# A change to a kernel

A Trainium2 kernel in Tile. Each change is traced through the code before it is run; then its result is given, and at the end why.

## The inputs

From the reference program:

~~~python
D_MODEL = 1024
BATCH = 1
SEQ = 512
DEPTH = 1
RET_HEADS = 4
RET_HEAD_DIM = 128
ATT_HEADS = 4
ATT_HEAD_DIM = 128
IDX_HEADS = 8
IDX_DIM = 64
RET_WIDTH = RET_HEADS * RET_HEAD_DIM
ATT_WIDTH = ATT_HEADS * ATT_HEAD_DIM
MIX_WIDTH = RET_WIDTH + ATT_WIDTH
FFN_HIDDEN = -(-(8 * D_MODEL) // (3 * 256)) * 256
TOPK_MAX = 256
ROPE_THETA = 10000.0
RET_CHUNK = 128
IDX_BLOCK = 128
ATT_BLOCK = 32
LN_EPS = 1e-5
DEEPNORM_ALPHA = (2.0 * DEPTH) ** 0.25
DEEPNORM_BETA = (8.0 * DEPTH) ** -0.25
IN_SIZES = (RET_WIDTH, RET_WIDTH, RET_WIDTH, RET_WIDTH,
            ATT_WIDTH, ATT_WIDTH, ATT_WIDTH,
            IDX_HEADS * IDX_DIM, IDX_DIM, IDX_HEADS)
IN_COLS = sum(IN_SIZES)
IN_SPLITS = tuple(int(s) for s in np.cumsum(IN_SIZES)[:-1])
kernel_name = "hybrid_retention_dsa_deepnorm"
_drawn_inputs = setup_inputs
def setup_inputs(seed: int = 0) -> dict:
    key = jax.random.key(seed)
    ks = jax.random.split(key, 12)
    f32 = jnp.float32
    x = jax.random.normal(ks[0], (BATCH, SEQ, D_MODEL), f32)
    start = jax.random.randint(ks[1], (BATCH, 1), 0, 4096, dtype=jnp.int32)
    positions = (start + jnp.arange(SEQ, dtype=jnp.int32)[None, :]).astype(jnp.int32)
    w_in = jax.random.normal(ks[2], (DEPTH, D_MODEL, IN_COLS), f32) * D_MODEL ** -0.5
    ret_gn_gain = 1.0 + 0.02 * jax.random.normal(ks[3], (DEPTH, RET_WIDTH), f32)
    w_out = jax.random.normal(ks[4], (DEPTH, MIX_WIDTH, D_MODEL), f32) * (MIX_WIDTH ** -0.5 * DEEPNORM_BETA)
    ln_mix_gain = 1.0 + 0.02 * jax.random.normal(ks[5], (DEPTH, D_MODEL), f32)
    ln_mix_bias = 0.02 * jax.random.normal(ks[6], (DEPTH, D_MODEL), f32)
    w_gate_up = jax.random.normal(ks[7], (DEPTH, D_MODEL, 2 * FFN_HIDDEN), f32) * D_MODEL ** -0.5
    w_down = jax.random.normal(ks[8], (DEPTH, FFN_HIDDEN, D_MODEL), f32) * (FFN_HIDDEN ** -0.5 * DEEPNORM_BETA)
    ln_ffn_gain = 1.0 + 0.02 * jax.random.normal(ks[9], (DEPTH, D_MODEL), f32)
    ln_ffn_bias = 0.02 * jax.random.normal(ks[10], (DEPTH, D_MODEL), f32)
    return {"x": x, "positions": positions, "w_in": w_in, "ret_gn_gain": ret_gn_gain,
            "w_out": w_out, "ln_mix_gain": ln_mix_gain, "ln_mix_bias": ln_mix_bias,
            "w_gate_up": w_gate_up, "w_down": w_down,
            "ln_ffn_gain": ln_ffn_gain, "ln_ffn_bias": ln_ffn_bias}
def setup_inputs(seed=0):
    import zlib
    import numpy as np
    out = dict(_drawn_inputs(seed))
    spreads = {}
    factors = {}
    for name, (base, spread) in spreads.items():
        noise = np.random.default_rng([zlib.crc32(name.encode()), seed]).standard_normal(out[name].shape)
        drawn = base * np.exp(spread * noise) if base else spread * noise
        out[name] = __import__('jax').numpy.asarray(drawn.astype(out[name].dtype))
    for name, factor in factors.items():
        out[name] = (out[name] * factor).astype(out[name].dtype)
    return out
~~~

## The kernel

This version passes the check below. Lines that stand in the diff are not repeated here, as marked.

~~~python
import math
from contextlib import ExitStack
import numpy as np
import concourse.bass as bass
import concourse.tile as tile
from concourse import mybir
from concourse._compat import with_exitstack
F32 = mybir.dt.float32
F32R = mybir.dt.float32r
I32 = mybir.dt.int32
AF = mybir.ActivationFunctionType
ALU = mybir.AluOpType
P = 128
S = 512
D = 1024
KT = D // P
NB = S // P
FH = 2816
NF = FH // P
HEADS = 4
IH = 8
TOPK = 128
EPS = 1e-5
ALPHA = 2.0 ** 0.25
ATT_SCALE = 128.0 ** -0.5
IDX_SCALE = (64.0 ** -0.5) * float(np.float32(8.0 ** -0.5))
MASKED = -3.0e38
TAKEN = -3.4e38
TAKEN_EDGE = -3.35e38
NEG = -1.0e30
MAGIC = 12582912.0
TWO_PI = 2.0 * math.pi
BIG = TWO_PI * 4096.0
def _parts(value, cuts):
    out, rest = [], value
    for c in cuts:
        q = math.floor(rest / 2.0 ** c) * 2.0 ** c
        out.append(q)
        rest -= q
    return out, rest
BIG_PARTS, BIG_REST = _parts(BIG, (8, 1, -6, -13, -20))
PI_PARTS, PI_REST = _parts(TWO_PI, (-9, -21))
BIG_TAIL = BIG - BIG_PARTS[0] - BIG_PARTS[1] - BIG_PARTS[2]
@with_exitstack
def hybrid_layer_kernel(ctx: ExitStack, tc: tile.TileContext, xT, x, pos, w0, wf, wt, wo,
                        wgu, wd, gng, lmg, lmb, lfg, lfb, ident_d, cols_d, masks_d, decay_d, out):
    nc = tc.nc
# ... lines 48 to 63 stand in the diff
    def mm3(acc, lh, ll, rh, rl, first, last):
# ... lines 65 to 131 stand in the diff
        n = slice(lo, S)
        V.tensor_tensor(t1[:, n], src[:, n], ct[:, n], op=ALU.mult)
        V.tensor_tensor(t2[0:64, n], src[64:128, n], st[64:128, n], op=ALU.mult)
        V.tensor_tensor(t2[64:128, n], src[0:64, n], st[0:64, n], op=ALU.mult)
# ... lines 136 to 219 stand in the diff
            if h == 0:
                V.tensor_scalar(acc[:, :n], rl[:, :n], wcol, 0.0, op0=ALU.mult, op1=ALU.add)
            else:
# ... lines 223 to 232 stand in the diff
            V.match_replace(out=a, in_to_replace=m8, in_values=a, imm_value=TAKEN)
            yield
        V.tensor_scalar(a, a, TAKEN_EDGE, NEG, op0=ALU.is_gt, op1=ALU.mult)
        yield
# ... lines 237 to 295 stand in the diff
        mv = sp.tile([P, 4, 2], F32, tag="mv", name="mv")
        for h in range(HEADS):
            V.bn_stats(st[:, h], rt[b][:, h * P:(h + 1) * P])
        for h in range(HEADS):
            V.bn_aggr(mv[:, h], st[:, h])
        r = rstd_of(mv[:, :, 1], 4)
        z = tmp("rz")
# ... lines 303 to 323 stand in the diff
                               op0=ALU.add, op1=ALU.max, accum_out=mx[:, 0:1])
        V.tensor_scalar(mx[:, 1:2], mx[:, 0:1], -ATT_SCALE, None, op0=ALU.mult)
        e = tmp("ae")
        A.activation(e[:, :n], st[:, :n], AF.Exp, scale=ATT_SCALE, bias=mx[:, 1:2], accum_out=mx[:, 2:3])
        V.reciprocal(mx[:, 3:4], mx[:, 2:3])
        p = tmp("ap")
        V.tensor_scalar(p[:, :n], e[:, :n], mx[:, 3:4], None, op0=ALU.mult)
# ... lines 331 to 337 stand in the diff
        pts = tmp("apts")
        A.copy(pts[:, :n], pt[:, :n])
# ... lines 340 to 369 stand in the diff
            cs = slice(i * S, i * S + S)
            V.scalar_tensor_tensor(y[:, cs], in0=y[:, cs], scalar=ALPHA, in1=halves[i], op0=ALU.mult, op1=ALU.add)
            V.bn_stats(st[:, i], y[:, cs])
        V.bn_aggr(mv, st)
# ... lines 374 to 474 stand in the diff
    cols[:, 0] = np.concatenate([inv, inv])
    cols[:64, 1] = 1.0
    cols[64:, 1] = -1.0
    cols[:, 2] = np.float32(math.pi / 2)
    q = np.arange(P)[:, None]
    k = np.arange(P)[None, :]
    masks = np.zeros((P, 2, P), np.float32)
    masks[:, 0] = np.where(k <= q, 0.0, MASKED)
    masks[:, 1] = np.where(k <= q, 0.0, NEG)
    i = np.arange(S)[None, :]
    j = np.arange(P)[:, None]
    decay = np.zeros((P, HEADS, S), np.float32)
    for h in range(HEADS):
        g = 1.0 - 2.0 ** (-5.0 - h)
        decay[:, h] = np.where(i >= j, g ** np.maximum(i - j, 0) * 128.0 ** -0.5, 0.0)
    return np.eye(P, dtype=np.float32), cols, masks, decay
def _layout(x, positions, w_in, ret_gn_gain, w_out, ln_mix_gain, ln_mix_bias, w_gate_up, w_down,
            ln_ffn_gain, ln_ffn_bias):
    x2 = x[0]
    w = w_in[0]
    rq, rk, rv, rg, aq, ak, av = (w[:, 512 * i:512 * i + 512] for i in range(7))
    iq, ik, iw = w[:, 3584:4096], w[:, 4096:4160], w[:, 4160:4168]
    w0 = np.zeros((D, 640), w.dtype)
    w0[:, 0:32] = ik[:, :32]
    w0[:, 32:40] = iw
    w0[:, 64:96] = ik[:, 32:]
    w0[:, 128:] = iq.reshape(D, 4, 2, 2, 32).transpose(0, 1, 3, 2, 4).reshape(D, 512)
    wf = np.stack([ak, aq, rk, rq]).reshape(4, KT, P, 2, 2, P).transpose(0, 3, 2, 4, 1, 5).reshape(8, P, 2, KT * P)
    wt = np.stack([av, rv, rg]).reshape(3, 2, 4, P, 512).transpose(0, 1, 3, 2, 4)
    wo = w_out[0].reshape(4, 2, P, D).transpose(0, 2, 1, 3)
    wgu = w_gate_up[0].reshape(KT, P, 2, NF, P).transpose(3, 1, 2, 0, 4).reshape(NF, P, 2, KT * P)
    wd = w_down[0].reshape(NF // 2, 2, P, D).transpose(0, 2, 1, 3)
    return [("xT", x2.T.reshape(KT, P, S)), ("x", x2), ("pos", positions[0]), ("w0", w0.reshape(KT, P, 640)),
            ("wf", wf), ("wt", wt), ("wo", wo), ("wgu", wgu), ("wd", wd), ("gng", ret_gn_gain[0]),
            ("lmg", ln_mix_gain[0]), ("lmb", ln_mix_bias[0]), ("lfg", ln_ffn_gain[0]), ("lfb", ln_ffn_bias[0])]
def kernel(**inputs):
    import concourse.bacc as _bacc
    from concourse.bass_utils import run_bass_kernel_spmd as _run
    named = _layout(**{k: np.asarray(v) for k, v in inputs.items()})
    named += list(zip(("ident", "cols", "masks", "decay"), _constants()))
    nc = _bacc.Bacc("TRN2", target_bir_lowering=False, num_devices=1)
    arrays, args = {}, []
    for name, a in named:
        a = np.ascontiguousarray(a)
        arrays[f"in_{name}_dram"] = a
        args.append(nc.dram_tensor(f"in_{name}_dram", a.shape, mybir.dt.from_np(a.dtype), kind="ExternalInput").ap())
    args.append(nc.dram_tensor("out_0_dram", (S, D), F32, kind="ExternalOutput").ap())
    with tile.TileContext(nc) as tc:
        hybrid_layer_kernel(tc, *args)
    r = _run(nc, [arrays], core_ids=[0])
    return r.results[0]["out_0_dram"].reshape(1, S, D)
~~~

## The check

Each version is built for the chip and then run in the instruction-level simulator with its race detector on. The run must end, and the outputs must be finite and agree with the reference within bounds. A version can fail by a data race, a semaphore race, a deadlock, NaN or inf, wrong values, a read of memory that it has not written, or a refusal by the build. The simulator fills memory that was never written with NaN and refuses most reads of bytes that still belong to an earlier tile. Tile gives a tile its slot at its first write; tiles of one tag take their slots in the order in which the code first writes them, while other ready work may be reordered; a deadlock over slots is found when the kernel is built.

## Change 1, to the kernel above

~~~diff
--- before.py
+++ after.py
@@ -48,16 +48,22 @@
     V, A, G, T = nc.vector, nc.scalar, nc.gpsimd, nc.tensor
     const = ctx.enter_context(tc.tile_pool(name="const", bufs=1))
     big = ctx.enter_context(tc.tile_pool(name="big", bufs=1))
-    wp = ctx.enter_context(tc.tile_pool(name="wp", bufs=2))
-    tp = ctx.enter_context(tc.tile_pool(name="tp", bufs=10))
+    wp = ctx.enter_context(tc.tile_pool(name="wp", bufs=3))
+    tp = ctx.enter_context(tc.tile_pool(name="tp", bufs=14))
     sp = ctx.enter_context(tc.tile_pool(name="sp", bufs=6))
-    psp = ctx.enter_context(tc.tile_pool(name="psp", bufs=8, space=bass.MemoryType.PSUM))
-    def ps(name):
-        return psp.tile([P, 512], F32, tag="ps", name=name)
-    def tmp(name):
-        return tp.tile([P, 512], F32, tag="t", name=name)
+    psp = ctx.enter_context(tc.tile_pool(name="psp", bufs=4, space=bass.MemoryType.PSUM))
+    def psd(name):
+        return psp.tile([P, 512], F32, tag="d", name=name)
+    def psu(name):
+        return psp.tile([P, 512], F32, tag="u", name=name)
+    def tmp(name, dt=F32):
+        return tp.tile([P, 512], dt, tag="t", name=name)
+    def unit(tag, name, dt=F32):
+        return big.tile([P, 4, S], dt, tag=tag, name=name)
     def dma(dst, src):
         nc.sync.dma_start(dst, src)
+    def row(v, n):
+        return bass.AP(tensor=v.tensor, offset=v.offset, ap=[[0, P], [1, n]])
     def split(eng_lo, hi, lo, src):
         A.copy(hi, src)
         eng_lo.tensor_tensor(lo, src, hi.bitcast(F32), op=ALU.subtract)
@@ -65,67 +71,79 @@
         T.matmul(acc, lhsT=lh, rhs=rh, start=first, stop=False)
         T.matmul(acc, lhsT=lh, rhs=rl, start=False, stop=False)
         T.matmul(acc, lhsT=ll, rhs=rh, start=False, stop=last)
-    xh = big.tile([P, KT, S], F32R, tag="xh", name="xh")
-    xl = big.tile([P, KT, S], F32R, tag="xl", name="xl")
+    xh2 = [unit(f"X{i}", f"xh{i}", F32R) for i in range(2)]
+    xl2 = [unit(f"X{2 + i}", f"xl{i}", F32R) for i in range(2)]
+    xh = [xh2[kt // 4][:, kt % 4] for kt in range(KT)]
+    xl = [xl2[kt // 4][:, kt % 4] for kt in range(KT)]
     cols = const.tile([P, 4], F32, name="cols")
     pos_i = tp.tile([P, S], I32, tag="t", name="pos_i")
     w0r, xr = [], []
     for kt in range(KT):
         r = wp.tile([P, 640], F32, tag="raw", name=f"w0r{kt}")
         q = tmp(f"xr{kt}")
-        dma(q, xT[kt])
+        nc.scalar.dma_start(q, xT[kt]) if kt == 0 else dma(q, xT[kt])
         dma(r, w0[kt])
         w0r.append(r)
         xr.append(q)
-        if kt == 0:
+        if kt == 1:
             dma(cols, cols_d)
-            dma(pos_i, bass.AP(tensor=pos.tensor, offset=pos.offset, ap=[[0, P], [1, S]]))
+            dma(pos_i, row(pos, S))
     ident = const.tile([P, P], F32, name="ident")
     masks = const.tile([P, 2, P], F32, name="masks")
     dma(ident, ident_d)
     dma(masks, masks_d)
-    ang = tmp("ang")
-    rr = tmp("rr")
-    hh = tmp("hh")
-    kk = tmp("kk")
-    V.tensor_copy(rr, pos_i)
-    V.tensor_scalar(ang, rr, cols[:, 0:1], None, op0=ALU.mult)
-    V.tensor_scalar(hh, ang, 1.0 / BIG, MAGIC, op0=ALU.mult, op1=ALU.add)
-    V.tensor_scalar(hh, hh, MAGIC, None, op0=ALU.subtract)
-    def sub_mul(dst, mult, const_, src):
-        V.scalar_tensor_tensor(dst, in0=mult, scalar=-const_, in1=src, op0=ALU.mult, op1=ALU.add)
-    for c in BIG_PARTS[:3]:
-        sub_mul(ang, hh, c, ang)
-    sub_mul(rr, hh, BIG_TAIL, ang)
-    V.tensor_scalar(kk, rr, 1.0 / TWO_PI, MAGIC, op0=ALU.mult, op1=ALU.add)
-    V.tensor_scalar(kk, kk, MAGIC, None, op0=ALU.subtract)
-    sub_mul(ang, kk, PI_PARTS[0], ang)
-    sub_mul(ang, hh, BIG_PARTS[3], ang)
-    sub_mul(ang, hh, BIG_PARTS[4], ang)
-    sub_mul(ang, kk, PI_PARTS[1], ang)
-    sub_mul(ang, hh, BIG_REST, ang)
-    sub_mul(ang, kk, PI_REST, ang)
-    V.tensor_scalar(kk, ang, 1.0 / TWO_PI, MAGIC, op0=ALU.mult, op1=ALU.add)
-    V.tensor_scalar(kk, kk, MAGIC, None, op0=ALU.subtract)
-    sub_mul(ang, kk, TWO_PI, ang)
-    tables = big.tile([P, 4, S], F32, tag="decay", name="tables")
+    tables = unit("s7", "tables")
     CT, ST, CI, SI = (tables[:, i] for i in range(4))
-    A.activation(ST, ang, AF.Sin, scale=cols[:, 1:2])
-    A.activation(rr, ang, AF.Abs)
-    A.activation(CT, rr, AF.Sin, scale=-1.0, bias=cols[:, 2:3])
-    for q in range(4):
-        dma(CI[32 * q:32 * q + 32], CT[0:64:2])
-        dma(SI[32 * q:32 * q + 32], ST[64 * (q // 2):64 * (q // 2) + 64:2])
-    acc0 = [ps(f"acc0_{i}") for i in range(5)]
+    def rotary_tables():
+        ang = tmp("ang")
+        rr = tmp("rr")
+        hh = tmp("hh")
+        kk = tmp("kk")
+        V.tensor_copy(rr, pos_i)
+        V.tensor_scalar(ang, rr, cols[:, 0:1], None, op0=ALU.mult)
+        V.tensor_scalar(hh, ang, 1.0 / BIG, MAGIC, op0=ALU.mult, op1=ALU.add)
+        V.tensor_scalar(hh, hh, MAGIC, None, op0=ALU.subtract)
+        def sub_mul(dst, mult, const_, src):
+            V.scalar_tensor_tensor(dst, in0=mult, scalar=-const_, in1=src, op0=ALU.mult, op1=ALU.add)
+        for c in BIG_PARTS[:3]:
+            sub_mul(ang, hh, c, ang)
+        sub_mul(rr, hh, BIG_TAIL, ang)
+        V.tensor_scalar(kk, rr, 1.0 / TWO_PI, MAGIC, op0=ALU.mult, op1=ALU.add)
+        V.tensor_scalar(kk, kk, MAGIC, None, op0=ALU.subtract)
+        sub_mul(ang, kk, PI_PARTS[0], ang)
+        sub_mul(ang, hh, BIG_PARTS[3], ang)
+        sub_mul(ang, hh, BIG_PARTS[4], ang)
+        sub_mul(ang, kk, PI_PARTS[1], ang)
+        sub_mul(ang, hh, BIG_REST, ang)
+        sub_mul(ang, kk, PI_REST, ang)
+        V.tensor_scalar(kk, ang, 1.0 / TWO_PI, MAGIC, op0=ALU.mult, op1=ALU.add)
+        V.tensor_scalar(kk, kk, MAGIC, None, op0=ALU.subtract)
+        sub_mul(ang, kk, TWO_PI, ang)
+        A.activation(ST, ang, AF.Sin, scale=cols[:, 1:2])
+        A.activation(rr, ang, AF.Abs)
+        A.activation(CT, rr, AF.Sin, scale=-1.0, bias=cols[:, 2:3])
+        for q in range(4):
+            dma(CI[32 * q:32 * q + 32], CT[0:64:2])
+            dma(SI[32 * q:32 * q + 32], ST[64 * (q // 2):64 * (q // 2) + 64:2])
+    acc0 = [psd(f"acc0_{i}") for i in range(4)] + [psu("acc0_4")]
     for kt in range(KT):
         wh = wp.tile([P, 640], F32R, tag="wh", name=f"w0h{kt}")
         wl = wp.tile([P, 640], F32R, tag="wl", name=f"w0l{kt}")
-        split(G, xh[:, kt], xl[:, kt], xr[kt])
-        split(V, wh, wl, w0r[kt])
-        for i in range(5):
-            o = 0 if i == 0 else P
-            c = slice(i * P, i * P + P)
-            mm3(acc0[i][:, o:], wh[:, c], wl[:, c], xh[:, kt, o:], xl[:, kt, o:], kt == 0, kt == KT - 1)
+        if kt == 0:
+            V.tensor_copy(wh, w0r[kt])
+            A.copy(xh[kt], xr[kt])
+            V.tensor_tensor(wl, w0r[kt], wh.bitcast(F32), op=ALU.subtract)
+            G.tensor_tensor(xl[kt], xr[kt], xh[kt].bitcast(F32), op=ALU.subtract)
+        else:
+            split(V if kt % 2 else G, xh[kt], xl[kt], xr[kt])
+            split(V, wh, wl, w0r[kt])
+        if kt == 1:
+            rotary_tables()
+        for p, (a, b) in enumerate(((wh, xh), (wl, xh), (wh, xl))):
+            for i in range(5):
+                o = 0 if i == 0 else P
+                T.matmul(acc0[i][:, o:], lhsT=a[:, i * P:i * P + P], rhs=b[kt][:, o:],
+                         start=(kt == 0 and p == 0), stop=(kt == KT - 1 and p == 2))
     def rope(dst, src, ct, st, lo=0):
         t1 = tmp("rt1")
         t2 = tmp("rt2")
@@ -136,84 +154,102 @@
         if dst is not None:
             G.tensor_tensor(dst, t1[:, n], t2[:, n], op=ALU.add)
         return t1, t2
-    ik2 = big.tile([P, 2, S], F32, tag="gb", name="ik2")
-    ik = [ik2[:, i] for i in range(2)]
-    G.memset(ik2, 0.0)
-    iqT = big.tile([P, 4, S - P], F32, tag="v2", name="iqT")
+    M = S - P
+    qa = big.tile([P, 4, M], F32R, tag="s4", name="qa")
+    qb = big.tile([P, 4, M], F32R, tag="s5", name="qb")
+    ql = big.tile([P, 4, M], F32R, tag="s6", name="ql")
+    kk3 = big.tile([P, 3, S], F32R, tag="s8", name="kk3")
+    kh, kl = kk3[:, 0], (kk3[:, 1], kk3[:, 2])
     iwr = tmp("iwr")
-    A.activation(iwr, acc0[0], AF.Copy, scale=IDX_SCALE)
-    t1, t2 = rope(None, acc0[0], CI, SI)
-    for i in range(2):
-        for half in (0, 64):
-            G.tensor_tensor(ik[i][half + 32 * i:half + 32 * i + 32], t1[half:half + 32], t2[half:half + 32], op=ALU.add)
-    for i in range(4):
-        rope(iqT[:, i], acc0[1 + i], CI, SI, P)
-    iwp = ps("iwp")
-    for j in range(1, NB):
-        T.transpose(iwp[:, j * P:(j + 1) * P], iwr[:, j * P:(j + 1) * P], ident)
     iw = const.tile([P, NB, IH], F32, name="iw")
-    A.copy(iw[:, 1:], iwp.rearrange("p (j c) -> p j c", c=P)[:, 1:, 32:32 + IH])
-    def load_w(src, name, shape):
-        r = wp.tile(shape, F32, tag="raw", name=f"{name}r")
+    def index_rope():
+        G.memset(kk3[:, 1:].bitcast(F32), 0.0)
+        A.activation(iwr, acc0[0], AF.Copy, scale=IDX_SCALE)
+        t1, t2 = rope(None, acc0[0], CI, SI)
+        ks = tmp("ks")
+        G.tensor_tensor(ks, t1, t2, op=ALU.add)
+        for b in (0, 64):
+            for i in range(2):
+                d = slice(b + 32 * i, b + 32 * i + 32)
+                s = slice(b, b + 32)
+                A.copy(kh[d], ks[s])
+            V.tensor_tensor(kl[0][s], ks[s], kh[s].bitcast(F32), op=ALU.subtract)
+            V.tensor_tensor(kl[1][d], ks[s], kh[s].bitcast(F32), op=ALU.subtract)
+        yield
+        for i in range(4):
+            qs = tmp("qs")
+            rope(qs[:, P:], acc0[1 + i], CI, SI, P)
+            A.copy(qa[:, i], qs[:, P:])
+            A.copy(qb[:, i], qs[:, P:])
+            G.tensor_tensor(ql[:, i], qs[:, P:], qa[:, i].bitcast(F32), op=ALU.subtract)
+            yield
+        dma(qa[32:64].bitcast(F32), ql[0:32].bitcast(F32))
+        dma(qa[96:128].bitcast(F32), ql[64:96].bitcast(F32))
+        dma(qb[0:32].bitcast(F32), ql[32:64].bitcast(F32))
+        dma(qb[64:96].bitcast(F32), ql[96:128].bitcast(F32))
+        iwp = psu("iwp")
+        for j in range(1, NB):
+            T.transpose(iwp[:, j * P:(j + 1) * P], iwr[:, j * P:(j + 1) * P], ident)
+        A.copy(iw[:, 1:], iwp.rearrange("p (j c) -> p j c", c=P)[:, 1:, 32:32 + IH])
+        yield
+    def load_w(src, name):
+        r = wp.tile([P, 2, 1024], F32, tag="raw", name=f"{name}r")
         dma(r, src)
         return r
-    lo_turn = [0]
-    def split_w(r, name, shape, pool_every=2):
-        h = wp.tile(shape, F32R, tag="wh", name=f"{name}h")
-        l = wp.tile(shape, F32R, tag="wl", name=f"{name}l")
-        for i in range(shape[1]):
-            lo_turn[0] += 1
-            eng = G if pool_every and lo_turn[0] % pool_every == 0 else V
-            split(eng, h[:, i], l[:, i], r[:, i])
+    def split_w(eng, r, name):
+        h = wp.tile([P, 1024], F32R, tag="wh", name=f"{name}h")
+        l = wp.tile([P, 1024], F32R, tag="wl", name=f"{name}l")
+        split(eng, h, l, r)
         return h, l
-    akT = big.tile([P, HEADS, S], F32, tag="q0", name="akT")
-    aqT = big.tile([P, HEADS, S], F32, tag="q1", name="aqT")
-    rkT = big.tile([P, HEADS, S], F32, tag="q2", name="rkT")
-    rqT = big.tile([P, HEADS, S], F32, tag="q3", name="rqT")
-    av = big.tile([P, NB, S], F32, tag="v0", name="av")
-    rv = big.tile([P, NB, S], F32, tag="v1", name="rv")
+    akT = unit("s0", "akT")
+    aqT = unit("s1", "aqT")
+    rkT = unit("s2", "rkT")
+    rqT = unit("s3", "rqT")
+    feats = [akT, aqT, rkT, rqT]
     gnb = const.tile([P, S], F32, name="gnb")
-    dma(gnb, bass.AP(tensor=gng.tensor, offset=gng.offset, ap=[[0, P], [1, S]]))
-    feats = [akT, aqT, rkT, rqT]
+    dma(gnb, row(gng, S))
     def proj_feature(c):
-        r = load_w(wf[c], f"wf{c}", [P, 2, KT * P])
-        h, l = split_w(r, f"wf{c}", [P, 2, KT * P])
-        dst = feats[c // 2]
+        r = load_w(wf[c], f"wf{c}")
         for i in range(2):
-            acc = ps(f"pf{c}_{i}")
+            h, l = split_w(G, r[:, i], f"wf{c}_{i}")
+            acc = psd(f"pf{c}_{i}")
             for kt in range(KT):
                 cs = slice(kt * P, kt * P + P)
-                mm3(acc, h[:, i, cs], l[:, i, cs], xh[:, kt], xl[:, kt], kt == 0, kt == KT - 1)
-            rope(dst[:, 2 * (c % 2) + i], acc, CT, ST)
+                mm3(acc, h[:, cs], l[:, cs], xh[kt], xl[kt], kt == 0, kt == KT - 1)
+            rope(feats[c // 2][:, 2 * (c % 2) + i], acc, CT, ST)
             yield
-    grg = [None]
+    tok = {}
     def proj_token(g):
-        hs = []
-        for c in range(2):
-            r = load_w(wt[g, c], f"wt{g}_{c}", [P, 4, S])
-            hs.append(split_w(r, f"wt{g}_{c}", [P, 4, S]))
-        if g == 2:
-            grg[0] = big.tile([P, NB, S], F32, tag="v2", name="grg")
-        for b in range(NB):
-            acc = ps(f"pt{g}_{b}")
-            bs = slice(b * P, b * P + P)
-            for kt in range(KT):
-                h, l = hs[kt // 4]
-                mm3(acc, xh[:, kt, bs], xl[:, kt, bs], h[:, kt % 4], l[:, kt % 4], kt == 0, kt == KT - 1)
-            if g == 2:
-                sg = tmp("sg")
-                A.activation(sg, acc, AF.Silu)
-                G.tensor_tensor(grg[0][:, b], sg, gnb, op=ALU.mult)
-            else:
-                A.copy((av, rv)[g][:, b], acc)
+        tok[g] = unit(("s4", "s5", "s6")[g], ("av", "rv", "grg")[g])
+        accs = [psd(f"pt{g}_{b}") for b in range(NB)]
+        for c in range(4):
+            if c % 2 == 0:
+                r = load_w(wt[g, c // 2], f"wt{g}_{c}")
+            h, l = split_w(G, r[:, c % 2], f"wt{g}_{c}")
+            for b in range(NB):
+                bs = slice(b * P, b * P + P)
+                for k in range(2):
+                    kt = 2 * c + k
+                    ks = slice(k * S, k * S + S)
+                    mm3(accs[b], xh[kt][:, bs], xl[kt][:, bs], h[:, ks], l[:, ks], kt == 0, kt == KT - 1)
+                if c == 3:
+                    if g == 2:
+                        sg = tmp("sg")
+                        A.activation(sg, accs[b], AF.Silu)
+                        G.tensor_tensor(tok[g][:, b], sg, gnb, op=ALU.mult)
+                    else:
+                        A.copy(tok[g][:, b], accs[b])
             yield
-    score = {}
+    score = unit("s9", "score")
     def logits(j):
         n = (j + 1) * P
-        acc = big.tile([P, S], F32, tag=f"x1_{j}", name=f"score{j}")
+        acc = score[:, j]
+        qs = slice((j - 1) * P, j * P)
         for h in range(IH):
-            lp = ps(f"lg{j}_{h}")
-            T.matmul(lp[:, :n], lhsT=iqT[:, h // 2, (j - 1) * P:j * P], rhs=ik[h % 2][:, :n], start=True, stop=True)
+            lp = psu(f"lg{j}_{h}")
+            q = (qa, qb)[h % 2][:, h // 2, qs]
+            T.matmul(lp[:, :n], lhsT=q, rhs=kh[:, :n], start=True, stop=False)
+            T.matmul(lp[:, :n], lhsT=q, rhs=kl[h % 2][:, :n], start=False, stop=True)
             rl = tmp("rl")
             A.activation(rl[:, :n], lp[:, :n], AF.Relu)
             wcol = iw[:, j, h:h + 1]
@@ -223,10 +259,9 @@
                 V.scalar_tensor_tensor(acc[:, :n], in0=rl[:, :n], scalar=wcol, in1=acc[:, :n], op0=ALU.mult, op1=ALU.add)
         d = slice(j * P, n)
         V.tensor_tensor(acc[:, d], acc[:, d], masks[:, 0], op=ALU.add)
-        score[j] = acc
     def topk(j):
         n = (j + 1) * P
-        a = score[j][:, :n]
+        a = score[:, j, :n]
         for it in range(TOPK // 8):
             m8 = sp.tile([P, 8], F32, tag="m8", name="m8")
             V.max(m8, a)
@@ -237,59 +272,48 @@
     def chain(*its):
         for it in its:
             yield from it
-    def interleave(main, side, ratio):
-        credit = 0.0
+    def interleave(main, *sides):
+        credit = [0.0] * len(sides)
         for _ in main:
-            credit += ratio
-            while credit >= 1.0 and next(side, "end") != "end":
-                credit -= 1.0
-        return side
-    for _ in chain(proj_feature(0), proj_feature(1)):
-        pass
-    for j in range(1, NB):
-        logits(j)
-    tk = chain(topk(1), topk(2), topk(3))
-    interleave(chain(*[proj_feature(c) for c in range(2, 8)], *[proj_token(g) for g in range(3)]), tk, 51 / 22)
-    for _ in tk:
-        pass
-    decay = big.tile([P, HEADS, S], F32, tag="decay", name="decay")
-    dma(decay, decay_d)
-    x1 = []
-    gb = big.tile([P, 2, D], F32, tag="gb", name="gbm")
-    for i, v in enumerate((lmg, lmb)):
-        dma(gb[:, i], bass.AP(tensor=v.tensor, offset=v.offset, ap=[[0, P], [1, D]]))
+            for i, (it, ratio) in enumerate(sides):
+                credit[i] += ratio
+                while credit[i] >= 1.0 and next(it, "end") != "end":
+                    credit[i] -= 1.0
+    def drain(it):
+        for _ in it:
+            pass
     half = const.tile([P, 4], F32, name="half")
     G.memset(half, -0.5)
-    mh = big.tile([P, KT, S], F32R, tag="xh", name="mh")
-    ml = big.tile([P, KT, S], F32R, tag="xl", name="ml")
     def rstd_of(var, n):
         e = sp.tile([P, 4], F32, tag="ve", name="ve")
         r = sp.tile([P, 4], F32, tag="rs", name="rs")
         V.tensor_scalar(e[:, :n], var, EPS, None, op0=ALU.add)
         G.tensor_tensor(r[:, :n], e[:, :n], half[:, :n], op=ALU.pow)
         return r
-    def put_mix(kt0, b, src):
+    mixt = {}
+    def put_mix(g, b, src):
         bs = slice(b * P, b * P + P)
         s3 = src.rearrange("p (k c) -> p k c", c=P)
-        A.copy(mh[:, kt0:kt0 + 4, bs], s3)
-        V.tensor_tensor(ml[:, kt0:kt0 + 4, bs], s3, mh[:, kt0:kt0 + 4, bs].bitcast(F32), op=ALU.subtract)
+        mh, ml = mixt[g]
+        A.copy(mh[:, :, bs], s3)
+        V.tensor_tensor(ml[:, :, bs], s3, mh[:, :, bs].bitcast(F32), op=ALU.subtract)
     rt = {}
     def ret_score(b, h):
-        sc = ps(f"rs{b}_{h}")
+        sc = psu(f"rs{b}_{h}")
         n = (b + 1) * P
         for d in range(b + 1):
             j = b - d
             T.matmul(sc[:, d * P:(d + 1) * P], lhsT=rkT[:, h, j * P:(j + 1) * P],
                      rhs=rqT[:, h, b * P:(b + 1) * P], start=True, stop=True)
         st = tmp("rst")
-        V.tensor_tensor(st[:, :n], sc[:, :n], decay[:, h, :n], op=ALU.mult)
+        V.tensor_tensor(st[:, :n], sc[:, :n], rt["decay"][:, h, :n], op=ALU.mult)
         rt[b, h] = st
     def ret_inner(b, h):
         if h == 0:
-            rt[b] = ps(f"ri{b}")
+            rt[b] = psu(f"ri{b}")
         hs = slice(h * P, h * P + P)
         for d in range(b + 1):
-            T.matmul(rt[b][:, hs], lhsT=rt[b, h][:, d * P:(d + 1) * P], rhs=rv[:, b - d, hs],
+            T.matmul(rt[b][:, hs], lhsT=rt[b, h][:, d * P:(d + 1) * P], rhs=tok[1][:, b - d, hs],
                      start=(d == 0), stop=(d == b))
     def ret_norm(b):
         st = sp.tile([P, 4, 6], F32, tag="st", name="st")
@@ -303,21 +327,31 @@
         for h in range(HEADS):
             hs = slice(h * P, h * P + P)
             V.tensor_scalar(z[:, hs], rt[b][:, hs], mv[:, h, 0:1], r[:, h:h + 1], op0=ALU.subtract, op1=ALU.mult)
+        rt[b] = z
+    def ret_gate(b):
         zz = tmp("rzz")
-        V.tensor_tensor(zz, z, grg[0][:, b], op=ALU.mult)
-        rt[b] = zz
-    def ret_put(b):
-        zp = ps(f"rz{b}")
+        V.tensor_tensor(zz, rt[b], tok[2][:, b], op=ALU.mult)
+        zp = psu(f"rz{b}")
         for h in range(HEADS):
             hs = slice(h * P, h * P + P)
-            T.transpose(zp[:, hs], rt[b][:, hs], ident)
+            T.transpose(zp[:, hs], zz[:, hs], ident)
         put_mix(0, b, zp)
+    def retention():
+        units = [(b, h) for b in range(NB) for h in range(HEADS)]
+        for i in range(len(units) + 1):
+            if i < len(units):
+                ret_score(*units[i])
+            if i >= 1:
+                ret_inner(*units[i - 1])
+                if units[i - 1][1] == HEADS - 1:
+                    ret_norm(units[i - 1][0])
+            yield
     at = {}
     def att_score(b, h):
         n = (b + 1) * P
-        sc = ps(f"as{b}_{h}")
+        sc = psu(f"as{b}_{h}")
         T.matmul(sc[:, :n], lhsT=aqT[:, h, b * P:n], rhs=akT[:, h, :n], start=True, stop=True)
-        bias = masks[:, 1] if b == 0 else score[b][:, :n]
+        bias = masks[:, 1] if b == 0 else score[:, b, :n]
         st = tmp("ast")
         mx = sp.tile([P, 4], F32, tag="mx", name="mx")
         V.tensor_tensor_reduce(out=st[:, :n], in0=sc[:, :n], in1=bias, scale=1.0, scalar=-3.0e38,
@@ -331,7 +365,7 @@
         at[b, h] = p
     def att_tr(b, h):
         n = (b + 1) * P
-        pt = ps(f"apt{b}_{h}")
+        pt = psu(f"apt{b}_{h}")
         for j in range(b + 1):
             js = slice(j * P, j * P + P)
             T.transpose(pt[:, js], at[b, h][:, js], ident)
@@ -340,30 +374,46 @@
         at[b, h] = pts
     def att_pv(b, h):
         if h == 0:
-            at[b] = ps(f"ao{b}")
+            at[b] = psu(f"ao{b}")
         hs = slice(h * P, h * P + P)
         for j in range(b + 1):
-            T.matmul(at[b][:, hs], lhsT=av[:, j, hs], rhs=at[b, h][:, j * P:(j + 1) * P],
+            T.matmul(at[b][:, hs], lhsT=tok[0][:, j, hs], rhs=at[b, h][:, j * P:(j + 1) * P],
                      start=(j == 0), stop=(j == b))
         if h == HEADS - 1:
-            put_mix(4, b, at[b])
-    units = [(b, h) for b in range(NB) for h in range(HEADS)]
-    todo = []
-    for i in range(len(units) + 6):
-        if i < len(units):
-            att_score(*units[i])
-            ret_score(*units[i])
-        if 0 <= i - 2 < len(units):
-            ret_inner(*units[i - 2])
-            if units[i - 2][1] == HEADS - 1:
-                ret_norm(units[i - 2][0])
-        if 0 <= i - 3 < len(units):
-            att_tr(*units[i - 3])
-        if 0 <= i - 4 < len(units):
-            att_pv(*units[i - 4])
-            if units[i - 4][1] == HEADS - 1:
-                ret_put(units[i - 4][0])
-    def norm(y, halves, g, dst):
+            put_mix(1, b, at[b])
+    def scores(b):
+        for h in range(HEADS):
+            att_score(b, h)
+    def values(b):
+        for i in range(HEADS + 1):
+            if i < HEADS:
+                att_tr(b, i)
+            if i >= 1:
+                att_pv(b, i - 1)
+    ir = index_rope()
+    interleave(chain(*[proj_feature(c) for c in range(4)]), (ir, 1.0))
+    drain(ir)
+    for j in range(1, NB):
+        logits(j)
+    tk = chain(topk(1), topk(2), topk(3))
+    interleave(chain(*[proj_feature(c) for c in range(4, 8)], proj_token(1)), (tk, 3.0))
+    rt["decay"] = unit("s7", "decay")
+    dma(rt["decay"], decay_d)
+    mixt[0] = unit("s8", "mrh", F32R), unit("s10", "mrl", F32R)
+    rets = retention()
+    interleave(proj_token(2), (tk, 3.0), (rets, 2.0))
+    interleave(proj_token(0), (tk, 3.0), (rets, 2.3))
+    drain(tk)
+    drain(rets)
+    mixt[1] = unit("X0", "mah", F32R), unit("X1", "mal", F32R)
+    x1p = [big.tile([P, 2, D], F32, tag=f"X{2 + i}", name=f"x1_{i}") for i in range(2)]
+    x1 = [x1p[b // 2][:, b % 2] for b in range(NB)]
+    gb = big.tile([P, 2, D], F32, tag="s2", name="gbm")
+    for b in range(NB):
+        dma(x1[b], x[b * P:(b + 1) * P])
+    for i, v in enumerate((lmg, lmb)):
+        dma(gb[:, i], row(v, D))
+    def norm(y, halves, g, store=None):
         st = sp.tile([P, 2, 6], F32, tag="lst", name="lst")
         mv = sp.tile([P, 2], F32, tag="lmv", name="lmv")
         for i in range(2):
@@ -374,101 +424,146 @@
         r = rstd_of(mv[:, 1:2], 1)
         for i in range(2):
             cs = slice(i * S, i * S + S)
-            V.tensor_scalar(y[:, cs], y[:, cs], mv[:, 0:1], r[:, 0:1], op0=ALU.subtract, op1=ALU.mult)
-            V.tensor_tensor(y[:, cs], y[:, cs], g[:, 0, cs], op=ALU.mult)
-            V.tensor_tensor(dst[:, cs], y[:, cs], g[:, 1, cs], op=ALU.add)
-    for b in range(NB):
-        x1.append(big.tile([P, D], F32, tag=f"x1_{b}", name=f"x1_{b}"))
-        dma(x1[b], x[b * P:(b + 1) * P])
-    yh = [big.tile([P, 4, S], F32R, tag=f"q{i}", name=f"yh{i}") for i in range(2)]
-    yl = [big.tile([P, 4, S], F32R, tag=f"q{2 + i}", name=f"yl{i}") for i in range(2)]
-    accm = [[ps(f"mx{b}_{i}") for i in range(2)] for b in range(NB)]
-    late_wo = []
-    for c in range(4):
-        r = load_w(wo[c], f"wo{c}", [P, 2, D])
-        h, l = split_w(r, f"wo{c}", [P, 2, D])
-        if c >= 2:
-            late_wo.append((c, h, l))
-            continue
-        for b in range(NB):
-            bs = slice(b * P, b * P + P)
-            for i in range(2):
-                cs = slice(i * S, i * S + S)
-                for k in range(2):
-                    kt = 2 * c + k
-                    mm3(accm[b][i], mh[:, kt, bs], ml[:, kt, bs], h[:, k, cs], l[:, k, cs], kt == 0, False)
-    def mix(b):
-        bs = slice(b * P, b * P + P)
+            V.scalar_tensor_tensor(y[:, cs], in0=y[:, cs], scalar=mv[:, 0:1], in1=g[:, 0, cs], op0=ALU.subtract, op1=ALU.mult)
         for i in range(2):
             cs = slice(i * S, i * S + S)
-            for c, h, l in late_wo:
-                for k in range(2):
-                    kt = 2 * c + k
-                    mm3(accm[b][i], mh[:, kt, bs], ml[:, kt, bs], h[:, k, cs], l[:, k, cs], False, kt == KT - 1)
-        norm(x1[b], accm[b], gb, x1[b])
+            V.scalar_tensor_tensor(y[:, cs], in0=y[:, cs], scalar=r[:, 0:1], in1=g[:, 1, cs], op0=ALU.mult, op1=ALU.add)
+            if store is not None:
+                dma(store[:, cs], y[:, cs])
+    yh = [unit(t, f"yh{i}", F32R) for i, t in enumerate(("s3", "s5"))]
+    yl = [unit(t, f"yl{i}", F32R) for i, t in enumerate(("s6", "s7"))]
     def turn(b):
         bs = slice(b * P, b * P + P)
         for i in range(2):
-            tr = ps(f"tr{b}_{i}")
+            tr = psu(f"tr{b}_{i}")
             for k in range(4):
                 T.transpose(tr[:, k * P:(k + 1) * P], x1[b][:, (4 * i + k) * P:(4 * i + k + 1) * P], ident)
             s3 = tr.rearrange("p (k c) -> p k c", c=P)
             A.copy(yh[i][:, :, bs], s3)
             V.tensor_tensor(yl[i][:, :, bs], s3, yh[i][:, :, bs].bitcast(F32), op=ALU.subtract)
-    for b in range(NB):
-        mix(b)
-        if b:
-            turn(b - 1)
-    turn(NB - 1)
-    gf = big.tile([P, 2, D], F32, tag="gb", name="gbf")
+    accm = {}
+    def mix_part(pair, g):
+        bl = (2 * pair, 2 * pair + 1)
+        if g == 0:
+            for b in bl:
+                accm[b] = [psd(f"mx{b}_{i}") for i in range(2)]
+        mh, ml = mixt[g]
+        ws = []
+        order = []
+        for c in range(2):
+            r = load_w(wo[2 * g + c], f"wo{pair}_{g}{c}")
+            for k in range(2):
+                ws.append(split_w(G if k else V, r[:, k], f"wo{pair}_{g}{c}{k}"))
+        def go(k, b):
+            bs = slice(b * P, b * P + P)
+            h, l = ws[k]
+            for i in range(2):
+                cs = slice(i * S, i * S + S)
+                mm3(accm[b][i], mh[:, k, bs], ml[:, k, bs], h[:, cs], l[:, cs], g == 0 and k == 0, g == 1 and k == 3)
+        if g == 0:
+            for k in range(4):
+                for b in bl:
+                    go(k, b)
+                yield
+        else:
+            for k in range(2):
+                for b in bl:
+                    go(k, b)
+            yield
+            for b in bl:
+                for k in range(2, 4):
+                    go(k, b)
+                norm(x1[b], accm[b], gb)
+                yield
+    scores(0)
+    ret_gate(0)
+    ret_gate(1)
+    m = mix_part(0, 0)
+    next(m)
+    scores(1)
+    next(m)
+    values(0)
+    ret_gate(2)
+    next(m)
+    scores(2)
+    next(m)
+    values(1)
+    ret_gate(3)
+    drain(m)
+    m = mix_part(0, 1)
+    next(m)
+    values(2)
+    next(m)
+    scores(3)
+    drain(m)
+    m = mix_part(1, 0)
+    next(m)
+    turn(0)
+    next(m)
+    values(3)
+    next(m)
+    turn(1)
+    drain(m)
+    drain(mix_part(1, 1))
+    gf = big.tile([P, 2, D], F32, tag="s9", name="gbf")
     for i, v in enumerate((lfg, lfb)):
-        dma(gf[:, i], bass.AP(tensor=v.tensor, offset=v.offset, ap=[[0, P], [1, D]]))
-    hA = big.tile([P, 8, S], F32, tag="xh", name="hA")
-    hB = big.tile([P, 8, S], F32, tag="xl", name="hB")
-    hC = big.tile([P, 4, S], F32, tag="v0", name="hC")
-    hD = big.tile([P, 4, S], F32, tag="v1", name="hD")
+        dma(gf[:, i], row(v, D))
+    hu = [unit(t, f"hu{i}") for i, t in enumerate(("s0", "s1", "s4", "s8", "s10", "X0"))]
     def hT(f):
-        return hA[:, f] if f < 8 else hB[:, f - 8] if f < 16 else hC[:, f - 16] if f < 20 else hD[:, f - 20]
-    for f in range(NF):
-        r = load_w(wgu[f], f"wg{f}", [P, 2, KT * P])
-        h, l = split_w(r, f"wg{f}", [P, 2, KT * P], 0)
-        accs = []
+        return hu[f // 4][:, f % 4]
+    def gate_up(f, parts):
+        r = load_w(wgu[f], f"wg{f}")
+        ws, accs = [], []
         for i in range(2):
-            acc = ps(f"gu{f}_{i}")
-            for kt in range(KT):
-                cs = slice(kt * P, kt * P + P)
-                mm3(acc, h[:, i, cs], l[:, i, cs], yh[kt // 4][:, kt % 4], yl[kt // 4][:, kt % 4], kt == 0, kt == KT - 1)
-            accs.append(acc)
+            ws.append(split_w(V, r[:, i], f"wg{f}_{i}"))
+            accs.append((psd if f % 2 else psu)(f"gu{f}_{i}"))
+        for lo, hi in parts:
+            ts = slice(lo, hi)
+            for i in range(2):
+                h, l = ws[i]
+                for kt in range(KT):
+                    cs = slice(kt * P, kt * P + P)
+                    mm3(accs[i][:, ts], h[:, cs], l[:, cs], yh[kt // 4][:, kt % 4, ts], yl[kt // 4][:, kt % 4, ts],
+                        kt == 0, kt == KT - 1)
+            yield
         sg = tmp("fg")
         A.activation(sg, accs[0], AF.Silu)
         V.tensor_tensor(hT(f), sg, accs[1], op=ALU.mult)
-    accd = [[ps(f"dn{b}_{i}") for i in range(2)] for b in range(NB)]
-    LATE = 4
+    first = [gate_up(f, ((0, 256), (256, 512))) for f in range(1)]
+    for g in first:
+        next(g)
+    turn(2)
+    turn(3)
+    for g in first:
+        drain(g)
+    for f in range(1, NF):
+        drain(gate_up(f, ((0, S),)))
+    accd = [[(psu, psd)[b % 2](f"dn{b}_{i}") for i in range(2)] for b in range(NB)]
+    LATE = 3
     late = []
     for c in range(NF // 2):
-        r = load_w(wd[c], f"wd{c}", [P, 2, D])
-        h, l = split_w(r, f"wd{c}", [P, 2, D], 0)
+        r = load_w(wd[c], f"wd{c}")
         for i in range(2):
             f = 2 * c + i
-            th = tp.tile([P, S], F32R, tag="t", name="th")
-            tl = tp.tile([P, S], F32R, tag="t", name="tl")
+            h, l = split_w(V, r[:, i], f"wd{c}_{i}")
+            th = tmp("th", F32R)
+            tl = tmp("tl", F32R)
             split(V, th, tl, hT(f))
             if f >= NF - LATE:
-                late.append((f, h, l, i, th, tl))
+                late.append((f, h, l, th, tl))
                 continue
             for b in range(NB):
                 bs = slice(b * P, b * P + P)
                 for n in range(2):
                     cs = slice(n * S, n * S + S)
-                    mm3(accd[b][n], th[:, bs], tl[:, bs], h[:, i, cs], l[:, i, cs], f == 0, False)
+                    mm3(accd[b][n], th[:, bs], tl[:, bs], h[:, cs], l[:, cs], f == 0, False)
     for b in range(NB):
         bs = slice(b * P, b * P + P)
         for n in range(2):
             cs = slice(n * S, n * S + S)
-            for f, h, l, i, th, tl in late:
-                mm3(accd[b][n], th[:, bs], tl[:, bs], h[:, i, cs], l[:, i, cs], False, f == NF - 1)
-        norm(x1[b], accd[b], gf, x1[b])
-        dma(out[b * P:(b + 1) * P], x1[b])
+            for f, h, l, th, tl in late:
+                mm3(accd[b][n], th[:, bs], tl[:, bs], h[:, cs], l[:, cs], False, f == NF - 1)
+        norm(x1[b], accd[b], gf, out[b * P:(b + 1) * P])
 def _constants():
     inv = (10000.0 ** (-np.arange(0, 128, 2) / 128.0)).astype(np.float32)
     cols = np.zeros((P, 4), np.float32)
~~~

### Trace

1. Hunks in order.
- Pools: wp bufs 3, tp bufs 14, PSUM split into tags "d" and "u" with 4 banks each; helpers `unit` ([P,4,512], 8 KiB per partition) and `row`.
- x split into units X0..X3; rotary tables become a function called at kt==1; acc0 is 4 "d" banks and 1 "u" bank.
- Indexer: qa, qb, ql (s4, s5, s6), kk3 (s8), four SBUF-to-SBUF DMAs; `split_w` per [P,1024]; `proj_token` uses new slices of `r`; `score` in s9.
- `topk` reads `score[:, j, :n]`.
- `interleave` takes several sides; `mixt`, `ret_gate`, `retention`.
- Attention on "u" banks, new schedule, x1 in X2/X3, `gb` in s2.
- `norm` fused; `mix_part`, `gate_up`, LATE=3, `hu` units.

2. SBUF space per partition. big has tags X0-X3 and s0-s10: 15 x 8192 = 122880 (x1p, gb and gf are [P,2,1024] fp32, also 8192). wp: raw 3 x 8192, wh 3 x 4096, wl 3 x 4096 = 49152. tp: 14 x 2048 = 28672. const: cols 128 padded at most, ident 512, masks 1024, iw 128, gnb 2048, half 128, about 4 KiB. sp: seven or eight small tags x 6, under 6.5 KiB even at 128 B each. The sum is 122880+49152+28672+3968+6144 = 210816 bytes. The Trainium skill's page "SBUF — State Buffer" gives about 208 KiB usable, 212992 bytes. The margin is about 2 KiB, so it fits narrowly.

3. First loop, tp slots. xr0..xr7 and pos_i take 9 slots. ang, rr, hh and kk add 4, for 13 of 14. raw has 3 slots for w0r0..7. w0r3 waits for the split of kt 0, which needs only slots in wh and wl, and those are free. acc0 holds all 4 "d" banks plus 1 "u" bank, each group in its own bank with `start` on its first matmul only. No cycle here.

4. `index_rope` against `proj_feature`. pf0_0 needs a "d" bank, and all four are held by acc0. The first `next(ir)` releases acc0[0] through the iwr copy and the rope. That work is written later in the code but has no dependence on pf0_0. In tag "t", the rt1/rt2 of pf0_0's rope are first written before iwr and the rt1/rt2 of index_rope. Tiles of one tag are first written in code order. So `iwr` (the read of acc0[0]) must follow the first write of pf0_0's rt1, `V.tensor_tensor(t1[:, n], src[:, n], ...)` with src = pf0_0.
- That write needs the matmuls into pf0_0.
- Those matmuls need a "d" slot.
- The "d" slots are held by acc0_0..acc0_3. `acc0 = [psd(...) for i in range(4)] + [psu("acc0_4")]` fills all 4.

Who reads acc0[0..3]? In the new code, only `index_rope`. acc0[0] is read by `A.activation(iwr, acc0[0], ...)` and `rope(None, acc0[0], CI, SI)`, and each writes a "t" tile for the first time. acc0[1..3] are read by `rope(qs[:, P:], acc0[1 + i], ...)`, which writes fresh rt1/rt2, also tag "t".

5. Check the code order. `ir = index_rope()` creates the generator and runs nothing. `interleave` does `for _ in main:` first, so `proj_feature(0)` runs up to its first `yield`: load_w, split_w, `psd("pf0_0")`, 24 matmuls, then `rope(feats[0][:, 0], acc, CT, ST)`. Only after that does credit reach 1.0 and `next(ir)` trace the memset, the iwr copy and the rope of acc0[0]. The cycle is:
- release of acc0_0 waits for the write of iwr and of index_rope's rt1/rt2;
- those "t" writes come after pf0_0's rt1 in tag order;
- pf0_0's rt1 waits for pf0_0's matmuls;
- pf0_0 waits for a release among acc0_0..3.
`iwr = tmp("iwr")` is called earlier, but the slot comes at first write, so this does not break the order. The rope reads of acc0[0] go to later "t" tiles in any case. acc0_1..3 are read later still. No "d" bank is ever freed, on any schedule. The passing code had 8 banks under one tag and roped acc0 before any projection. This is a slot deadlock.

6. `proj_token` shapes. `load_w` makes r as [P,2,1024], and `wt[g, c//2]` is [P,4,512]: same element count, 2048 per partition, contiguous on both sides. r[:, c%2] holds kt = 4(c//2)+2(c%2)+k = 2c+k, which matches `h[:, ks]`. How the builder treats the differing shapes in `dma_start` is not printed. This call is traced at the fifth-and-later stage, before scheduling, so a refusal at trace time would come before the deadlock. That possibility stays open.

7. Partition starts in `index_rope`. For b=0, d ends as 32:64. `kl[1][32:64] = ks[0:32] - kh[0:32]`: both inputs start at partition 0, and only the output moves. For b=64 both inputs start at 64. The Trainium skill's page "VectorE: DVE Perf Modes" has the back end compare input start partitions only, and these agree. `G.memset(kk3[:, 1:].bitcast(F32), 0.0)` and the bitcast DMAs write fp32r tiles through fp32 views. The Trainium skill does not say whether a matmul consumer of such tiles is refused.

8. Logits arithmetic. For an even head, qa holds hi in rows 0:32 and 64:96 and lo in rows 32:64 and 96:128. kh is duplicated, so the first matmul gives (hi+lo)·kh. kl[0] is non-zero on the hi rows only, so the second adds hi·lo. For an odd head qb mirrors this with kl[1]. The three-term product is consistent.

9. Later schedule, briefly. `scores(1)` runs before `values(0)`, so 8 `p` tiles are live, plus z for blocks 2 and 3, plus st and e: 12 of 14. In `mix_part`, wh has 3 slots and 4 weights; ws[3] waits for `go(0, b)`. For g=1 in pair 0 those reads need `put_mix(1, ...)` of blocks 0 and 1, which are traced earlier. `scores(3)` and `values(3)` precede their consumers in pair 1. With LATE=3, f=19..21 hold exactly 3 wh slots. `norm` computes ((y-mean)·g)·r+b, which equals the old form. None of this is reached before step 5.

10. Forecast. The cycle in step 5 follows from printed lines and the stated tag-order rule, and it holds on every schedule: four "d" banks are pinned by acc0, and their readers are ordered behind pf0_0's rope. The build should report it when it schedules slots. A trace-time refusal of the reshaped `wt` DMA or the fp32r bitcast writes, or an SBUF overflow at the 2 KiB margin, is possible but not shown by the printed lines, so it ranks second. The expected outcome is a deadlock.

Verdict before the run: it deadlocks (chance of passing: 10 in 100).

### Result

The version deadlocked.

~~~text
DeadlockException: Deadlock detected!
Tile x1_0_1873 (needed by I-1876, InstDMACopy from kernel.py::64) is waiting for a slot of tag 'X2' of pool 'big' (bufs=1); all of that tag's slots are held by xl0_75.
Tile x1_1_1874 (needed by I-1878, InstDMACopy from kernel.py::64) is waiting for a slot of tag 'X3' of pool 'big' (bufs=1); all of that tag's slots are held by xl1_76.
Tile decay_1358 (needed by I-1359, InstDMACopy from kernel.py::64) is waiting for a slot of tag 's7' of pool 'big' (bufs=1); all of that tag's slots are held by tables_117.
Tile pf0_0_346 (needed by I-347, InstMatmult from kernel.py::71) is waiting for a slot of tag 'd' of pool 'psp' (bufs=4); all of that tag's slots are held by acc0_0_118, acc0_1_119, acc0_2_120, acc0_3_121.
Tile wf1_1h_486 (needed by I-488, InstTensorCopy from kernel.py::68) is waiting for a slot of tag 'wh' of pool 'wp' (bufs=3); all of that tag's slots are held by wf0_0h_342, wf0_1h_394, wf1_0h_441.
Tile wf4r_841 (needed by I-842, InstDMACopy from kernel.py::64) is waiting for a slot of tag 'raw' of pool 'wp' (bufs=3); all of that tag's slots are held by wf1r_439, wf2r_531, wf3r_622.
If the tiles on a line above must be live at the same time, raise bufs= for their tag or give some of them another tag.
  line 617, in kernel: with tile.TileContext(nc) as tc:
~~~

## Trying a fix

Step 5 found this fault: the message shows pf0_0_346 waiting for one of the 4 "d" slots, held by acc0_0_118 to acc0_3_121. A reader of acc0[0] has to be traced before proj_feature(0); one early `next(ir)` supplies it and keeps the interleaving.

~~~diff
--- before.py
+++ after.py
@@ -392,4 +392,5 @@
                 att_pv(b, i - 1)
     ir = index_rope()
+    next(ir)
     interleave(chain(*[proj_feature(c) for c in range(4)]), (ir, 1.0))
     drain(ir)
~~~

The iwr copy and the first rope now precede pf0_0's rope in tag "t", so acc0_0 is freed without pf0_0. Each later feature bank follows a traced reader of the bank it can take. Of the "t" tiles of that first step only iwr stays past it, one of 14 "t" slots. Recounts of the later "d", "u", "wh" and "t" tiles show no cycle. The fp32 views written into fp32r tiles remain a risk that the deadlock may have hidden. Chance of passing: 80 in 100.

The patched version passed the check.

The patch cures the fault for the check; the patched version was not run on a chip. "keeps the interleaving" is too wide: the first of six steps of `index_rope` is now traced ahead of `proj_feature(0)`, and five stay interleaved. "has to be" is too strict: the readers of any one of acc0_0 to acc0_3, traced before pf0_0's rope, would free a "d" slot, and taking a second `acc0` bank from `psu` would leave one free; neither was tried.

## Why change 1 failed

The rule comes from the check's description: tiles of one tag are first written in code order. When every slot of a tag is held, the readers that free at least one of them must therefore not stand, through another tag, behind the tile that waits for a slot. The message names the slots but not that edge through "t". Before the change, one PSUM tag had 8 slots, `acc0` held 5, and the ropes that read it were traced before any projection.

On a chip. The build stops while the instructions are being ordered, so no program exists and nothing reaches a chip.

The trace in hindsight. Steps 4 and 5 decided it, and they hold.

Steps 2, 6 and 7 rested on unprinted builder behaviour. The patched version keeps the pools, the reshaped `wt` DMA and the fp32r bitcast writes, so the build and the simulator accept all three; this settles nothing about the chip.

To carry over. When a change splits a tag or moves a tile's readers later in the code, count the slots held when the next tile of that tag is first written. If none is free, check that the readers which free one slot do not stand behind the new tile's own consumers in any shared tag.
